# A change to a kernel

A Trainium2 kernel in raw Bass. Each change is traced through the code before it is run; then its result is given, and at the end why.

## The inputs

From the reference program:

~~~python
D_MODEL = 1024
BATCH = 1
SEQ = 1024
DEPTH = 1
DEC_BATCH = 1
DEC_SEQ = 32
PAST_LEN = 1024
CHUNK = 64
Q_BLOCK = 128
HEAD_DIM = 64
FOX_HEADS = 8
DSA_HEADS = 8
DSA_KV_HEADS = 2
IDX_HEADS = 4
IDX_DIM = 64
IDX_TOPK_MAX = 256
ROPE_THETA = 500000.0
ROT_DIM = HEAD_DIM // 4
FOX_WIDTH = FOX_HEADS * HEAD_DIM
DSA_WIDTH = DSA_HEADS * HEAD_DIM
DSA_KV_WIDTH = DSA_KV_HEADS * HEAD_DIM
MIX_WIDTH = FOX_WIDTH + DSA_WIDTH
D_FF = -(-8 * D_MODEL // (3 * 256)) * 256
ALPHA = (2 * DEPTH) ** 0.25
BETA = (8 * DEPTH) ** -0.25
LN_EPS = 1e-5
FORGET_BIAS_INIT = 3.0
IN_SIZES = (FOX_WIDTH, FOX_WIDTH, FOX_WIDTH, FOX_HEADS,
            DSA_WIDTH, DSA_KV_WIDTH, DSA_KV_WIDTH, IDX_HEADS * IDX_DIM, IDX_DIM, IDX_HEADS)
IN_WIDTH = sum(IN_SIZES)
IN_VALUE_PARTS = (2, 6)
kernel_name = "fox_dsa_hybrid_stream_step"
_drawn_inputs = setup_inputs
def setup_inputs(seed: int = 0) -> dict:
    key = jax.random.key(seed)
    ks = jax.random.split(key, 20)
    f32 = jnp.float32
    n = lambda k, s: jax.random.normal(k, s, f32)
    x_prompt = n(ks[0], (BATCH, SEQ, D_MODEL))
    x_sample = n(ks[1], (DEC_BATCH, DEC_SEQ, D_MODEL))
    cache_fox_k = n(ks[2], (DEPTH, DEC_BATCH, PAST_LEN, FOX_HEADS, HEAD_DIM))
    cache_fox_v = n(ks[3], (DEPTH, DEC_BATCH, PAST_LEN, FOX_HEADS, HEAD_DIM)) * BETA
    cache_fox_logf = jax.nn.log_sigmoid(FORGET_BIAS_INIT + n(ks[4], (DEPTH, DEC_BATCH, PAST_LEN, FOX_HEADS)))
    cache_dsa_k = n(ks[5], (DEPTH, DEC_BATCH, PAST_LEN, DSA_KV_HEADS, HEAD_DIM))
    cache_dsa_v = n(ks[6], (DEPTH, DEC_BATCH, PAST_LEN, DSA_KV_HEADS, HEAD_DIM)) * BETA
    cache_idx_k = n(ks[7], (DEPTH, DEC_BATCH, PAST_LEN, IDX_DIM))
    col_scale = jnp.concatenate([jnp.full((sz,), BETA if i in IN_VALUE_PARTS else 1.0, f32)
                                 for i, sz in enumerate(IN_SIZES)])
    w_in = n(ks[8], (DEPTH, D_MODEL, IN_WIDTH)) * D_MODEL ** -0.5 * col_scale
    b_forget = FORGET_BIAS_INIT + 0.5 * n(ks[9], (DEPTH, FOX_HEADS))
    w_out = n(ks[10], (DEPTH, MIX_WIDTH, D_MODEL)) * MIX_WIDTH ** -0.5 * BETA
    ln1_g = 1.0 + 0.05 * n(ks[11], (DEPTH, D_MODEL))
    ln1_b = 0.02 * n(ks[12], (DEPTH, D_MODEL))
    w_gate = n(ks[13], (DEPTH, D_MODEL, D_FF)) * D_MODEL ** -0.5
    w_up = n(ks[14], (DEPTH, D_MODEL, D_FF)) * D_MODEL ** -0.5 * BETA
    w_down = n(ks[15], (DEPTH, D_FF, D_MODEL)) * D_FF ** -0.5 * BETA
    ln2_g = 1.0 + 0.05 * n(ks[16], (DEPTH, D_MODEL))
    ln2_b = 0.02 * n(ks[17], (DEPTH, D_MODEL))
    return {"x_prompt": x_prompt, "x_sample": x_sample,
            "cache_fox_k": cache_fox_k, "cache_fox_v": cache_fox_v, "cache_fox_logf": cache_fox_logf,
            "cache_dsa_k": cache_dsa_k, "cache_dsa_v": cache_dsa_v, "cache_idx_k": cache_idx_k,
            "w_in": w_in, "b_forget": b_forget, "w_out": w_out, "ln1_g": ln1_g, "ln1_b": ln1_b,
            "w_gate": w_gate, "w_up": w_up, "w_down": w_down, "ln2_g": ln2_g, "ln2_b": ln2_b}
def setup_inputs(seed=0):
    import zlib
    import numpy as np
    out = dict(_drawn_inputs(seed))
    spreads = {}
    factors = {'cache_fox_k': 2.694,
     'cache_fox_logf': 8.0,
     'cache_dsa_k': 3.407,
     'cache_idx_k': 3.069,
     'ln1_b': 2.841,
     'ln2_b': 2.88}
    for name, (base, spread) in spreads.items():
        noise = np.random.default_rng([zlib.crc32(name.encode()), seed]).standard_normal(out[name].shape)
        drawn = base * np.exp(spread * noise) if base else spread * noise
        out[name] = __import__('jax').numpy.asarray(drawn.astype(out[name].dtype))
    for name, factor in factors.items():
        out[name] = (out[name] * factor).astype(out[name].dtype)
    return out
~~~

## The kernel

This version passes the check below. Parts that the changes do not touch are left out, as marked.

~~~python
import concourse.bass as bass
from concourse import mybir
F32 = mybir.dt.float32
F32R = mybir.dt.float32r
BF16 = mybir.dt.bfloat16
FP16 = mybir.dt.float16
I32 = mybir.dt.int32
I8 = mybir.dt.int8
I16 = mybir.dt.int16
U16 = mybir.dt.uint16
ALU = mybir.AluOpType
ACT = mybir.ActivationFunctionType
P = 128
D = 1024
KD = D // P
SEQ, NEW, PAST = 1024, 32, 1024
ROWS = SEQ + NEW
NT = SEQ // P
# ... lines 19 to 26 left out
D_FF = -(-8 * D // (3 * 256)) * 256
# ... lines 28 to 60 left out
class Places:
    def __init__(self, nc, start, end):
        self.nc, self.at, self.end = nc, start, end
    def __call__(self, name, shape, dt):
        n = 2 if dt in (BF16, FP16) else 4
        for s in shape[1:]:
            n *= s
        t = self.nc.alloc_sbuf_tensor_at(name, shape, dt, offset=self.at)
        self.at += -(-n // 32) * 32
        assert self.at <= self.end, (name, self.at - self.end)
        return t
def build(nc, d):
# ... lines 73 to 103 left out
    d["down_a"] = nc.dram_tensor("down_a", (7, NB, P, 4 * P), F32, kind="Internal").ap()
    d["down_w"] = nc.dram_tensor("down_w", (4, NB, P, 4 * P), F32, kind="Internal").ap()
    d["kept"] = nc.dram_tensor("kept_rows", (4, P, D), F32, kind="Internal").ap()
# ... lines 107 to 129 left out
    return sum(n for _, n in GROUPS[g][1])
# ... lines 131 to 151 left out
    for to, of in (("qT_hi", "qT_lo"), ("kT_hi", "kT_hi"), ("kT_lo", "kT_lo")):
        sp.dma_start(f32(c[to][lower, c_, cols]), f32(c[of][upper, c_, cols])).then_inc(c["stacked_odd"], 16)
def project(nc, d, c):
    from contextlib import ExitStack
    with ExitStack() as ctx:
# ... lines 157 to 220 left out
        w0_loaded, w_loaded, w_hi_done, w_lo_done = sem("w0_loaded"), sem("w_loaded"), sem("w_hi_done"), sem("w_lo_done")
# ... lines 222 to 304 left out
        def _(sp):
            def load_w(g):
                if g >= 2:
                    sp.wait_ge(w_hi_done, g)
                    sp.wait_ge(w_lo_done, g)
# ... lines 310 to 321 left out
            sp.dma_start(bf[:, :], d["b_forget"].partition_broadcast(P)).then_inc(small_loaded, 16)
# ... lines 323 to 378 left out
            sp.dma_start(c["key_bias0"][:, :], d["negc"][0].partition_broadcast(P)).then_inc(c["kb_loaded0"], 16)
# ... lines 380 to 384 left out
        def _(act):
            def split_w(g):
# ... lines 387 to 391 left out
                nc.scalar.copy(hi[:, :, 0:n], raw[:, :, 0:n]).then_inc(w_hi_done, 1)
            def copy_out(u):
# ... lines 394 to 420 left out
                nc.scalar.copy(dst, bank(u, rows, n)).then_inc(unit_out, 1)
            def index_hi():
                for t, r0, rows in TILES:
                    act.wait_ge(i_tr, t + 1)
                    src = pi[:, (t % 6) * 512:(t % 6) * 512 + 3 * P].rearrange("p (a r) -> p a r", a=3)
                    nc.scalar.copy(iT_hi[:, :, r0:r0 + rows], src[:, :, 0:rows]).then_inc(i_hi, 1)
            def planes(j):
# ... lines 428 to 431 left out
                nc.scalar.copy(lo_plane(j), halves.bitcast(U16)[:, 0:2 * L:2]).then_inc(planes_done, 1)
# ... lines 433 to 451 left out
            for k in range(KD):
# ... lines 453 to 456 left out
                nc.scalar.copy(x_hi[:, k, :], x_raw[:, k, :]).then_inc(x_hi_done, 1)
# ... lines 458 to 511 left out
        def _(pool):
# ... lines 513 to 527 left out
            def split_w(g):
# ... lines 529 to 531 left out
                nc.gpsimd.tensor_tensor(lo[:, :, 0:n], raw[:, :, 0:n], f32(hi[:, :, 0:n]), ALU.subtract)\
                    .then_inc(w_lo_done, 1)
# ... lines 534 to 585 left out
        def _(pe):
            def unit(u, ks=range(KD)):
# ... lines 588 to 590 left out
                if ks[0] == 0:
                    if u and u == OF_GROUP[g][0]:
                        pe.wait_ge(w_lo_done, g + 1)
# ... lines 594 to 671 left out
        def _(dve):
# ... lines 673 to 686 left out
            for k in range(KD):
                dve.wait_ge(x_hi_done, k + 1)
                last = nc.vector.tensor_tensor(w0_lo[:, k, :], w0_raw[:, k, :], f32(w0_hi[:, k, :]), ALU.subtract)
                if k == KD - 1:
                    last.then_inc(w_lo_done, 1)
# ... lines 692 to 814 left out
            for j0 in range(0, NSEG, 2):
# ... lines 816 to 820 left out
                for s in range(5):
                    for i, j in enumerate(pair):
# ... lines 823 to 830 left out
                        if s == 1:
                            if j == 3:
                                dve.wait_ge(w_lo_done, NG)
# ... lines 834 to 863 left out
        for i, it in enumerate(items):
# ... lines 865 to 870 left out
        return min(it.i for it in self.items if self.parts[part][0][0] < it.keys)
class Piece:
    def __init__(self, batch, part, at):
        self.batch, self.part, self.at = batch, part, at
# ... lines 875 to 914 left out
    before = list(reversed(batches[0].items))
    items = before + [it for slot in slots for it in slot.logits]
    for n, it in enumerate(items):
        it.n = n
        it.opens_area = all(o.batch is not it.batch for o in items[:n])
        it.small = it.batch.b % 2 == 1 and not it.sample
        it.after = [o for o in items[:n] if o.sample or it.sample or o.small == it.small][-1:]
# ... lines 922 to 924 left out
    for it in before:
        did += 1
        it.biased = did
# ... lines 928 to 931 left out
        for it in slot.logits:
# ... lines 933 to 952 left out
        after = batches[batch.b + 2]
# ... lines 954 to 970 left out
def attention(nc, ctx, pl, exps, scales, c, tag, batches, parts_of_steps, ahead, source, loads, pe_first, act_first, dve_first, logits, bias,
# ... lines 972 to 976 left out
    steps, slots, before, items = plan(batches, parts_of_steps, ahead)
    spread = before[1::2] if spread else []
    if spread:
        for n, it in enumerate(before):
# ... lines 981 to 1008 left out
        at = 1024 if it.small else 0
# ... lines 1010 to 1017 left out
    def _(sp):
        def load_scales(batch):
# ... lines 1020 to 1022 left out
            sp.dma_start(scales[:, :], c["scale_rows"][batch.b].partition_broadcast(P)).then_inc(scales_loaded, 16)
# ... lines 1024 to 1086 left out
        for it in before:
# ... lines 1088 to 1138 left out
        for it in before:
# ... lines 1140 to 1162 left out
    def _(pool):
        scaled = [0]
        def values(g):
            i = groups.index(g)
            if scaled[0]:
                pool.wait_ge(normed, scaled[0])
            if i >= 2:
                pool.wait_ge(pv_done, batches[closes[groups[i - 2]]].last.k + 1)
            v = source(pool, g)
            nc.gpsimd.tensor_copy(v_parts[g % 2][:, :, 0:HD], v).then_inc(v_hi_done, 1)
            pool.wait_ge(v_hi_done, i + 1)
            nc.gpsimd.tensor_tensor(v_parts[g % 2][:, :, HD:2 * HD], v, f32(v_parts[g % 2][:, :, 0:HD]),
                                    ALU.subtract).then_inc(v_lo_done, 1)
# ... lines 1176 to 1221 left out
        for it in before:
# ... lines 1223 to 1252 left out
def fox(nc, d, c):
    from contextlib import ExitStack
    with ExitStack() as ctx:
# ... lines 1256 to 1300 left out
        def load_bias(sp, h):
            sp.dma_start(key_bias[h % 2][:, :], d["negc"][h].partition_broadcast(P)).then_inc(kb_loaded[h % 2], 16)
# ... lines 1303 to 1377 left out
        def pe_between(pe, i):
            in_wait({1: 13, 3: 7}.get(i, 0))
# ... lines 1380 to 1463 left out
def dsa(nc, d, c):
    from contextlib import ExitStack
    with ExitStack() as ctx:
# ... lines 1467 to 1574 left out
        def round_k(act, i):
            x, cols = k_views(i)
            act.wait_ge(k_tr, i + 1)
            nc.scalar.copy(kT_hi[:, 0:2, cols], x).then_inc(k_hi, 1)
# ... lines 1579 to 1700 left out
        def act_beside(act, slot):
# ... lines 1702 to 1705 left out
            for k in W_ACT.get(n, ()):
                act.wait_ge(w_loaded[k % W_RAW], w_at[k % W_RAW] + 16 * (k // W_RAW + 1))
                nc.scalar.copy(w_hi[:, k, :], w_raw[k % W_RAW][:, :]).then_inc(wo_hi_done, 1)
            if n == M_FIRST:
                act.wait_ge(S["sems"]["pv_done"], batches[NT - 1].last.k + 1)
                act.wait_ge(S["sems"]["normed"], 2 * (both + 1))
                nc.scalar.copy(mT_hi[:, :, :], mT[:, :, first_cols]).then_inc(m_hi, 1)
# ... lines 1713 to 1728 left out
class Norm:
    def __init__(self, nc, pl, tag, gain, shift, loaded, signals, earlier=None):
        self.nc, self.gain, self.shift, self.loaded = nc, gain, shift, loaded
# ... lines 1732 to 1745 left out
    def moments(self, dve, t, rows, y):
        v = self.nc.vector
        v.bn_stats(self.stats[0:rows, t, 0:6], y[:, 0:512])
        self.settled(dve, v.bn_stats(self.stats[0:rows, t, 6:12], y[:, 512:D]))
# ... lines 1750 to 1768 left out
    def centred(self, dve, t, y):
        dve.wait_ge(self.loaded, 32)
        return self.nc.vector.scalar_tensor_tensor(y, y, self.mv[:, t, 0:1], self.gain[:, :], ALU.subtract, ALU.mult)
    def shifted(self, dve, t, y, cols, n):
        dve.wait_ge(self.rstd_done, self.rstd_at + n + 2)
        return self.nc.vector.scalar_tensor_tensor(y, y, self.rstd[:, t:t + 1], self.shift[:, cols], ALU.mult, ALU.add)
    def scaled(self, dve, t, rows, y, out, n):
        dve.wait_ge(self.loaded, 32)
        v = self.nc.vector
        self.settled(dve, v.scalar_tensor_tensor(y, y, self.mv[0:rows, t, 0:1], self.gain[0:rows, :], ALU.subtract,
                                                 ALU.mult))
        dve.wait_ge(self.rstd_done, self.rstd_at + n + 2)
        return v.scalar_tensor_tensor(out, y, self.rstd[0:rows, t:t + 1], self.shift[0:rows, :], ALU.mult, ALU.add)
# ... lines 1782 to 1784 left out
def mix_out(nc, d, c, sem, pp, t_rows):
# ... lines 1786 to 1788 left out
    rows_out = c["rows"] = pl("rows", [P, NT + 1, D], F32)
# ... lines 1790 to 1793 left out
    dead = Places(nc, low_at + 2 * 4 * D, low_at + W_RAW * 4 * D)
    gain, shift = dead("ln1_gain", [P, D], F32), dead("ln1_shift", [P, D], F32)
    x_row = [dead("x_row0", [P, D], F32)]
    pl = Places(nc, c["mT_hi_at"] + 4 * D, c["end"])
    x_row.append(pl("x_row1", [P, D], F32))
    pre = [pl(f"pre{s}", [P, D], F32) for s in range(2)]
    mT_s = Places(nc, c["after_mT"], c["after_mix"])("mT_sample", [P, KD, 2 * NEW], F32R)
    c["ln1_gain_at"], c["x_row0_at"] = low_at + 2 * 4 * D, low_at + 4 * 4 * D
    s_lower = Places(nc, c["end"] // 64 * 64 - 5120, c["end"])("mix_s_lower", [NEW, D], F32)
    norm = c["ln1"] = Norm(nc, pl, "ln1", gain, shift, sem("mix_ln_loaded"),
# ... lines 1804 to 1806 left out
    py = pp[:, 4:8, :].rearrange("p b n -> p (b n)")
    x_loaded, x_at = c["loaded"][5:7], c["loaded_at"][5:7]
    w_lo_done, m_hi, m_lo = c["wo_lo_done"], c["mT_hi_done"], c["mT_lo_done"]
# ... lines 1810 to 1814 left out
    def sync(sp):
# ... lines 1816 to 1824 left out
        sp.dma_start(gain[:, :], d["ln1_g"].partition_broadcast(P)).then_inc(norm.loaded, 16)
        sp.dma_start(shift[:, :], d["ln1_b"].partition_broadcast(P)).then_inc(norm.loaded, 16)
# ... lines 1827 to 1830 left out
    def tensor(pe, before_last, within_last):
        for p in range(NT):
# ... lines 1833 to 1839 left out
            for half in range(2):
                cols = slice(512 * half, 512 * half + 512)
                out = py[:, 1024 * (p % 2) + 512 * half:1024 * (p % 2) + 512 * half + 512]
                for k in range(KD):
                    if p == 0 and half == 0:
                        pe.wait_ge(w_lo_done, k + 1)
# ... lines 1846 to 1866 left out
    def scalar(act):
        def mix_hi(p):
# ... lines 1869 to 1873 left out
            high = mT_hi[p % 2] if p < NT else mT_s
            nc.scalar.copy(high[:, :, 0:rows], mT[:, :, r0:r0 + rows]).then_inc(m_hi, 1)
        mix_hi(1)
        act.wait_ge(tr_done, 1)
        nc.scalar.copy(mT[:, :, SEQ:ROWS], pt).then_inc(s_copied, 1)
        for p in range(2, NT):
# ... lines 1880 to 1882 left out
            if p == SAMPLE_AT + 1:
                act.wait_ge(product, SAMPLE_AT + 1)
                nc.scalar.copy(s_lower[:, :], ys[NEW:2 * NEW, :]).then_inc(s_copied, 1)
    order_of_places = list(range(SAMPLE_AT)) + [NT] + list(range(SAMPLE_AT, NT))
    def gpsimd(pool):
        norm.power_first()
        def mix_lo(p):
            _, r0, rows = TILES[MIX_ORDER[p]]
            pool.wait_ge(m_hi, (place_of(p) if p < NT else SAMPLE_AT) + 1)
            high, low = (mT_hi[p % 2], mT_lo[p % 2]) if p < NT else (mT_s, mT_s[:, :, NEW:2 * NEW])
            nc.gpsimd.tensor_tensor(low[:, :, 0:rows], mT[:, :, r0:r0 + rows], f32(high[:, :, 0:rows]), ALU.subtract)\
# ... lines 1894 to 1906 left out
    def vector(dve, beside):
        for n, p in enumerate(order_of_places):
# ... lines 1909 to 1917 left out
            else:
# ... lines 1919 to 1925 left out
                nc.vector.scalar_tensor_tensor(y, x_row[p % 2][:, :], ALPHA, py[:, 1024 * (p % 2):1024 * (p % 2) + D],
# ... lines 1927 to 1931 left out
NB = D_FF // (2 * P)
NF = D_FF // P
PART = ROWS // 2
PIECE = PART // 2
KH = KD // 2
SLOTS = 9
RAWS = 4
# ... lines 1939 to 1945 stand in the diff
NQ = len(SCHEME)
Q_OF = {a: q for q, (a, _, _) in enumerate(SCHEME)}
DOWN = [("A11", "B11", 0), ("A12", "B21", 0), ("S2", "T2", 4), ("S1", "T1", 0), ("S4", "B22", 0), ("S3", "T3", 4), ("A22", "T4", 0)]
A_AT = {"A11": 0, "A12": 1, "A22": 2, "S1": 3, "S2": 4, "S3": 5, "S4": 6}
W_AT = {"T1": 0, "T3": 1, "T4": 2, "T2": 3}
OPENS = [True, False, True, True, False, False, True]
# ... lines 1952 to 1957 stand in the diff
    return s + 1 - sum(1 for p in range(2, 7) if p * NB + NB - 1 < s)
def added_at(p, i, k):
    return sum(4 * len(ADDED[x]) for x in range(p)) + i * len(ADDED[p]) + k + 1
# ... lines 1961 to 1966 left out
S_HIGHS = {"first": ["B12", "B22 kept", "B11", "B21"], "T1": ["T1"], "T2": ["T2"], "rest": ["T3", "T4", "B22"]}
# ... lines 1968 to 1996 left out
def mix_and_ffn(nc, d, c):
    from contextlib import ExitStack
    with ExitStack() as ctx:
# ... lines 2000 to 2011 left out
        high = Places(nc, c["after_rows"], c["end"])
        raw_at = low.at
        raw = [low("gate_raw", [P, KD, 2 * P], F32), low("up_raw", [P, KD, 2 * P], F32)]
        a_s = low("act_sample", [P, NF, NEW], F32)
        hi, lo, slot_at = {}, {}, [0] * NQ
        for q in (1, 3, 4, 5, 0, 2, 6):
            name, place = SCHEME[q][1], middle if q < NQ - 1 else high
# ... lines 2019 to 2021 left out
        u2, u3 = middle("u2", [P, PART], F32), middle("u3", [P, PART], F32)
        ring_at = high.at
        w_hi, w_lo = [], []
# ... lines 2025 to 2030 stand in the diff
        spare_at = high.at
        p1, other = high("p1", [P, PART], F32), high("other", [P, PART], F32)
        for name, at in (("T1", [gated_at + j * 2 * D for j in range(4)]),
                         ("T2", [c["x_row0_at"], c["x_row0_at"] + 2 * D, c["ln1_gain_at"], c["ln1_gain_at"] + 2 * D])):
            t_rows[name] = [Places(nc, x, x + 2 * D)(f"rows_{name}_{j}", [P, D // 2], F32) for j, x in enumerate(at)]
# ... lines 2036 to 2043 left out
            [(1, b11), (2, t2), (3, b11 + 2 * size), (4, t2 + 2 * size), (5, t2 + 4 * size), (5, t2 + 6 * size),
             (6, t2 + 8 * size), (7, b22), (7, b22 + 2 * size)])]
        raws = [Places(nc, at, at + size)(f"down_raw{i}", [P, 3 * 4 * P], F32) for i, at in enumerate(
# ... lines 2047 to 2053 stand in the diff
        s_lower = Places(nc, spare_at, c["end"])("sample_lower", [NEW, D], F32)
        bank = {"X": 0, "Y": 2, "Z": 4, "V": 6}
        def area(name):
            return pp[:, bank[name]:bank[name] + 2, 0:PIECE]
# ... lines 2058 to 2062 left out
        w_mixed, w_hi_done, w_lo_done, product_done = sem("w_mixed"), sem("w_hi_done"), sem("w_lo_done"), sem("product_done")
        p1_copied, u2_done, u3_done = sem("p1_copied"), sem("u2_done"), sem("u3_done")
        c11_done, c22_done, c21_done, c12_done = sem("c11_done"), sem("c22_done"), sem("c21_done"), sem("c12_done")
        silu_done, times_up, s_kept, a_stored = sem("silu_done"), sem("times_up"), sem("s_kept"), sem("a_stored")
        raw_loaded, raw_at_first = c["loaded"][2:6], c["loaded_at"][2:6]
        (t_loaded, t_stored, s_stored), (t_loaded_at, t_stored_at, s_stored_at) = c["loaded"][6:9], c["loaded_at"][6:9]
        s_summed, rows_moved, t_summed = sem("s_summed"), sem("rows_moved"), sem("t_summed")
# ... lines 2070 to 2073 left out
        ln_loaded, scaled_done, y_stored = sem("ln_loaded"), sem("scaled_done"), sem("y_stored")
        norm = Norm(nc, low, "ln2", gain, shift, ln_loaded, c["ln1"].signals, c["ln1"])
# ... lines 2076 to 2078 left out
        NM = 2 * NB
        NP = NM * NQ
        def cols(t):
            if t == 4:
                return lambda x: x[:, :, :].rearrange("p k (c r) -> p k c r", c=2)[:, :, :, 2 * P:PIECE]
            at = t // 2 * PIECE + t % 2 * P
# ... lines 2085 to 2104 left out
        def of_gated(name):
            return gated[:, int(name[1]) - 1, int(name[2]) - 1, :]
        LN_ROUND = [list(range(0, 4)), list(range(4, 8))]
        @block.sync
        def _(sp):
            def load(m):
                if m >= 2:
                    sp.wait_ge(w_lo_done, NQ * (m - 1))
                b = m // 2
                sp.dma_start(raw[m % 2][:, :, :], d["w_gate" if m % 2 == 0 else "w_up"][:, b * 256:(b + 1) * 256].rearrange(
                    "(k p) n -> p k n", p=P)).then_inc(w_loaded[m % 2], 16)
            def store_a(b):
                sp.wait_ge(s_kept, b + 1)
                for name, of in (("A11", "C11"), ("A12", "C21"), ("A22", "C22")):
                    sp.dma_start(d["down_a"][A_AT[name], b].rearrange("p (c n) -> p c n", c=2), prompt(of_gated(of)))\
# ... lines 2120 to 2137 stand in the diff
                    .then_inc(t_stored, 16)
            def load_step(s):
                p, b = s // NB, s % NB
                left, right, _ = DOWN[p]
                if s >= RAWS:
                    sp.wait_ge(lo_done, s - RAWS + 1)
                else:
                    sp.wait_ge(*[(w_lo_done, NP - NQ), (product_done, NP - NQ + 3), (w_lo_done, NP), (product_done, NP - NQ + 6)][s])
                if left[0] == "S":
                    sp.wait_ge(s_stored, s_stored_at + 16 * (b + 1))
                else:
                    sp.wait_ge(a_stored, 48 * (b + 1))
                raw, loaded = raws[s % RAWS], raw_loaded[s % RAWS]
                sp.dma_start(raw[:, 0:4 * P], d["down_a"][A_AT[left], b]).then_inc(loaded, 16)
                if wide(s):
                    f = 2 * b + p
                    sp.dma_start(raw[:, 4 * P:12 * P], d["w_down"][f * P:(f + 1) * P, :]).then_inc(loaded, 16)
                elif right == "B22":
                    f = 2 * b + 1
                    sp.dma_start(raw[:, 4 * P:8 * P], d["w_down"][f * P:(f + 1) * P, 512:D]).then_inc(loaded, 16)
                else:
                    sp.wait_ge(t_stored, t_stored_at + 32 * (b + 1))
                    sp.dma_start(raw[:, 4 * P:8 * P], d["down_w"][W_AT[right], b]).then_inc(loaded, 16)
            def store_rows(t, n):
                _, r0, rows = TILES[t]
                sp.wait_ge(scaled_done, n + 1)
                sp.dma_start(d["y"][r0:r0 + rows, :], y[0:rows, t, :]).then_inc(y_stored, 16)
            mix_sync(sp)
            load(0)
# ... lines 2167 to 2205 stand in the diff
                store_rows(t, 5 + i)
            for i, t in enumerate(LN_ROUND[1][2:]):
                for half in range(2):
# ... lines 2209 to 2213 left out
        def _(pe):
            def transposes(name, j):
# ... lines 2216 to 2225 left out
                rows = {"B11": y[:, t, 0:512], "B21": y[:, t, 512:D], "B22": y[:, t + 4, 512:D]}[name] if name[0] == "B" \
# ... lines 2227 to 2243 left out
            def products(n, q, chunks=(0, 1), ks=range(KH)):
                _, name, to = SCHEME[q]
                opens = q in (0, 1, 3, 5)
                for k in ks:
                    wh, wl = w_hi[n % 2][:, k, :], w_lo[n % 2][:, k, :]
                    for i, (l, x) in enumerate([(wh, hi), (wh, lo), (wl, hi)]):
                        for ch in chunks:
                            mm = nc.tensor.matmul(pp[:, bank[to] + ch, 0:PIECE], l, x[name][:, k, ch * PIECE:(ch + 1) * PIECE],
# ... lines 2252 to 2256 left out
            pe.wait_ge(w_lo_done, 1)
# ... lines 2258 to 2267 left out
            pe.wait_ge(w_lo_done, 2)
# ... lines 2269 to 2275 left out
            pe.wait_ge(w_lo_done, 3)
# ... lines 2277 to 2280 left out
            pe.wait_ge(w_lo_done, 4)
# ... lines 2282 to 2288 left out
            pe.wait_ge(w_lo_done, 5)
# ... lines 2290 to 2297 left out
            pe.wait_ge(w_lo_done, 6)
            pe.wait_ge(h_lo, lowered_at("T4", 3))
            products(5, 5).then_inc(product_done, 1)
            pe.wait_ge(w_lo_done, 7)
            pe.wait_ge(c22_done, 1)
            products(6, 6).then_inc(product_done, 1)
            for m in range(1, NM):
                for q in range(NQ):
                    n = m * NQ + q
                    pe.wait_ge(w_lo_done, n + 1)
                    if q == 0:
                        if m % 2:
                            pe.wait_ge(silu_done, 4 * (m // 2) + 1)
                        else:
                            pe.wait_ge(c11_done, m // 2)
# ... lines 2313 to 2328 left out
            def before_tile(p, i):
                if p == 0:
                    pe.wait_ge(*((c11_done, NB) if i < 2 else (u3_done, NM)))
                elif p == 1:
                    pe.wait_ge(added, added_at(0, i, 2))
                elif p == 2:
                    pe.wait_ge(*((c12_done, NM) if i < 2 else (sample_out, 3)))
# ... lines 2336 to 2339 left out
            def tile_product(s, i):
                p, b = s // NB, s % NB
# ... lines 2342 to 2347 left out
                mm = nc.tensor.matmul(out, ls[:, rows], hs[:, cols], start=False, stop=b == NB - 1, skip_group_check=True)
                if b == NB - 1:
# ... lines 2350 to 2352 left out
            def sample_product(s):
                p, b = s // NB, s % NB
                hs, ls = slot(s)
                f = 2 * b + p
                if s == 0:
                    pe.wait_ge(c21_done, NM)
                    pe.wait_ge(pair_lo, 1)
                for half in range(2):
# ... lines 2361 to 2363 left out
                    mm = nc.tensor.matmul(pp[0:NEW, 6 + half, :], a_pair[:, f, 0:NEW], ls[:, cols], start=False,
                                          stop=s == 2 * NB - 1, skip_group_check=True)
                mm.then_inc(use_done, 1)
            samples = list(range(2 * NB))
            for p in range(7):
                first, late = p * NB, (p + 1) * NB - TILE_BY_TILE[p]
# ... lines 2370 to 2376 left out
                for i in range(4):
                    for s in range(late, first + NB):
# ... lines 2379 to 2381 left out
                while p == 0 and samples[0] < NB:
                    sample_product(samples.pop(0))
        @block.scalar
        def _(act):
            def split(n):
# ... lines 2387 to 2398 left out
                nc.scalar.copy(w_hi[n % 2][:, :, :], weight(m, name)).then_inc(w_hi_done, 1)
            def silu(b, name, i):
                if name == "C11":
                    act.wait_ge(product_done, 2 * b * NQ + at_of(2 * b, 2) + 1)
                    if b >= 1:
                        act.wait_ge(a_stored, 48 * b)
# ... lines 2405 to 2411 left out
            def highs(name, j):
# ... lines 2413 to 2415 left out
                nc.scalar.copy(cols_of(j)(hi[name]), bank_area(name, j)).then_inc(h_hi, 1)
            def sample_highs(part):
                if part == "first":
                    act.wait_ge(h_tr, transposed("S", "first"))
                    nc.scalar.copy(s_sum("T4"), s_block("B12")).then_inc(h_hi, 1)
                    nc.scalar.copy(s_sum("B22"), s_block("B22")).then_inc(h_hi, 1)
                    for of in ("B11", "B21"):
                        nc.scalar.copy(s_cols(hi[of]), s_block(of)).then_inc(h_hi, 1)
# ... lines 2424 to 2426 left out
                for name in S_HIGHS[part]:
                    nc.scalar.copy(s_cols(hi[name]), s_sum(name)).then_inc(h_hi, 1)
            def keep_p1(m):
                act.wait_ge(product_done, m * NQ + 1)
# ... lines 2431 to 2436 stand in the diff
            for x in COPIED[len(EARLY):]:
                highs(*x)
                if x == ("T2", 0):
# ... lines 2440 to 2456 left out
            for m in range(1, NM):
                for q in range(NQ):
                    n = m * NQ + q
                    if q == 0:
                        keep_p1(m)
# ... lines 2462 to 2468 stand in the diff
                        elif q == 6:
                            silu(m // 2, "C21", 2)
                    elif q == 0:
                        silu(m // 2, "C12", 3)
            def split_step(s):
# ... lines 2474 to 2477 left out
                if before < 0:
                    act.wait_ge(product_done, NP - NQ + after)
                elif before % NB == NB - 1 and not wide(before):
                    act.wait_ge(tile_done, 4 * (before // NB + 1))
                else:
                    act.wait_ge(use_done, uses_up_to(before))
# ... lines 2484 to 2490 stand in the diff
                elif s == S_OUT:
                    act.wait_ge(use_done, 2 * NB)
                    act.wait_ge(c12_done, NM)
                    nc.scalar.copy(s_lower[:, :].rearrange("p (h n) -> p h n", h=2), pp[NEW:2 * NEW, 6:8, :])\
# ... lines 2495 to 2500 left out
        def _(pool):
            mix_gpsimd(pool)
            def split(n):
                m, q = n // NQ, order(n // NQ)[n % NQ]
                if n == 0:
                    pool.wait_ge(pre_done, NT + 1)
                pool.wait_ge(w_hi_done, n + 1)
                nc.gpsimd.tensor_tensor(w_lo[n % 2][:, :, :], weight(m, SCHEME[q][0]), f32(w_hi[n % 2][:, :, :]),
# ... lines 2509 to 2519 stand in the diff
                nc.gpsimd.tensor_tensor(of_gated(name), of_gated(name), other[:, :], ALU.mult).then_inc(times_up, 1)
            def differences(name, j):
                t = TILE_ORDER[j]
                left, right = {"T2": (y[:, t + 4, 512:D], t_rows["T1"][j]), "T3": (y[:, t + 4, 512:D], y[:, t + 4, 0:512]),
                               "T4": (t_rows["T2"][j], y[:, t, 512:D])}[name]
# ... lines 2525 to 2556 left out
            for m in range(1, NM):
                for q in range(NQ):
                    n = m * NQ + q
                    b = m // 2
                    if n + 2 < NP:
# ... lines 2562 to 2568 left out
            last_of(NB - 1)
            for n, t in enumerate([NT] + LN_ROUND[0]):
                norm.root(pool, t, TILES[t][2], n)
            for n, t in enumerate(LN_ROUND[1]):
                norm.root(pool, t, P, 5 + n)
                if n < 2:
                    pool.wait_ge(times_rstd, n + 1)
                    nc.gpsimd.tensor_tensor(y[:, t, :], y[:, t, :], shift[:, :], ALU.add).then_inc(scaled_done, 1)
        @block.vector
        def _(dve):
            def mix_weights(m, names):
                dve.wait_ge(w_loaded[m % 2], w_at[m % 2] + 16 * (m // 2 + 1))
                for name in names:
                    if m >= 1:
                        dve.wait_ge(w_lo_done, NQ * (m - 1) + at_of(m - 1, Q_OF[name]) + 1)
                    x, z, op = {"S1": ("A21", "A22", ALU.add), "S2": ("S1", "A11", ALU.subtract),
                                "S3": ("A11", "A21", ALU.subtract), "S4": ("A12", "S2", ALU.subtract)}[name]
                    if name in ("S2", "S4"):
# ... lines 2587 to 2589 left out
                n = 12 * P if wide(s) else 8 * P
                _, hs, ls = slots[s % SLOTS]
                dve.wait_ge(hi_done, s + 1)
                nc.vector.tensor_tensor(ls[:, 0:n], raws[s % RAWS][:, 0:n], f32(hs[:, 0:n]), ALU.subtract).then_inc(lo_done, 1)
# ... lines 2594 to 2605 stand in the diff
                                                            (part(4), a12, part(2), ALU.subtract))):
                    if i >= 2:
                        dve.wait_ge(s_summed, 4 * b + 2 * i - 3)
                    nc.vector.tensor_tensor(out, left, right, op).then_inc(s_summed, 1)
            def sum_weights(n):
                dve.wait_ge(t_loaded, t_loaded_at + 32 * (n + 1))
                b11, b12, b21, b22 = (t_parts[n % 2][:, i, :] for i in range(4))
                for i, (out, left, right) in enumerate(((b11, b12, b11), (b12, b22, b12), (b22, b22, b11), (b21, b22, b21))):
                    if i >= 2:
                        dve.wait_ge(t_summed, 4 * n + i)
                    nc.vector.tensor_tensor(out, left, right, ALU.subtract).then_inc(t_summed, 1)
# ... lines 2617 to 2644 left out
            def early_lows():
                for x in EARLY:
                    lows(*x)
                    if x == ("B11", 2):
                        mix_weights(0, ("S1",))
            mix_vector(dve, early_lows)
            for x in LOWERED[len(EARLY):]:
# ... lines 2652 to 2654 left out
                elif x == ("S", "rest"):
                    mix_weights(0, ("S3", "S4"))
                elif x == ("T3", 1):
                    second_sum(0)
            for m in range(NM):
# ... lines 2660 to 2667 stand in the diff
                    nc.vector.tensor_tensor(two(of_gated("C11")), two(of_gated("C11")), area("X"), ALU.mult)\
# ... lines 2669 to 2676 stand in the diff
                if not up and b >= 1:
                    dve.wait_ge(a_stored, 48 * b)
                if up and b >= 1:
# ... lines 2680 to 2685 stand in the diff
                if up:
                    dve.wait_ge(times_up, 3 * b + 1)
                nc.vector.tensor_tensor(two(other[:, :] if up else of_gated("C21")), two(u3[:, :]), area("V"), ALU.subtract)\
                    .then_inc(c21_done, 1)
                if m == NM - 1:
# ... lines 2691 to 2696 stand in the diff
                nc.vector.tensor_tensor(two(other[:, :] if up else of_gated("C12")), area("Z"), two(u2[:, :]), ALU.add)\
                    .then_inc(c12_done, 1)
# ... lines 2699 to 2705 stand in the diff
                    if before is None:
                        ins = nc.vector.scalar_tensor_tensor(o, o, ALPHA, new, ALU.mult, ALU.add)
                    else:
# ... lines 2709 to 2714 left out
            def add_samples():
                o = y[0:NEW, NT, :].rearrange("p (h n) -> p h n", h=2)
                dve.wait_ge(use_done, 2 * NB)
# ... lines 2718 to 2733 left out
            for s in range(2, STEPS):
                lower_step(s)
                if s == 3:
                    dve.wait_ge(pair_hi, 1)
                    nc.vector.tensor_tensor(a_pair[:, :, NEW:2 * NEW], a_s[:, :, :], f32(a_pair[:, :, 0:NEW]), ALU.subtract)\
# ... lines 2739 to 2746 stand in the diff
                elif s == S_OUT:
                    add_samples()
                elif s == S_OUT + 1:
                    add_lower()
                elif s == S_SCALE:
                    scale_rows(NT, 0)
                elif s == 4 * NB + 3:
                    for i in range(4):
                        add(3, i)
                for p, at in ((1, S_SCALE + 1), (2, 3 * NB + 4), (4, 5 * NB + 3)):
# ... lines 2757 to 2764 left out
                if 5 * NB + 5 <= s and (s - 5 * NB) % 2 and (s - 5 * NB - 5) // 2 < 4:
                    i = (s - 5 * NB - 5) // 2
# ... lines 2767 to 2778 left out
_OUTS = {"y": (ROWS, D), "fkT": (FOX_H * HD, ROWS), "fv": (ROWS, FOX_H * HD), "logf": (ROWS, FOX_H),
         "dk": (ROWS, KV_H * HD), "dv": (ROWS, KV_H * HD), "ik": (ROWS, HD)}
_SCRATCH = {"dq": (ROWS, DSA_H * HD), "negc": (FOX_H, SEQ), "bias_s": (FOX_H, KEYS_S)}
def kernel(**inputs):
# ... lines 2783 to 2791 left out
    arrays = {
        "x": x, "xT": x.T, "cos": tiled(np.cos(ang)), "sin": tiled(np.sin(ang)),
        "w_in": i["w_in"][0], "b_forget": i["b_forget"][0], "w_out": i["w_out"][0],
        "ln1_g": i["ln1_g"][0], "ln1_b": i["ln1_b"][0], "ln2_g": i["ln2_g"][0], "ln2_b": i["ln2_b"][0],
# ... lines 2796 to 2818 left out
~~~

## The check

Each version is built for the chip and then run in the instruction-level simulator with its race detector on. The run must end, and the outputs must be finite and agree with the reference within bounds. A version can fail by a data race, a semaphore race, a deadlock, NaN or inf, wrong values, a read of memory that it has not written, or a refusal by the build. The simulator fills memory that was never written with NaN and refuses most reads of bytes that still belong to an earlier tile. The race detector takes semaphore waits and drains, with what follows from them, as order. Queue order serves between TensorE's matmuls and transposes, except in the row-tile case below; on another engine it does not order a compute instruction's write after an earlier compute instruction's read, whatever the distance. It also counts as data races, when nothing orders them, two engines on one PSUM bank and 32-partition quadrant, reads included; two matmuls from different row tiles of one tiling mode into one bank and quadrant; and two Pool instructions in which different Q7 cores both read or both write the same 16 partitions, the cores being counted from each operand's start partition. A wait on an engine's compute instruction covers its earlier compute instructions. Most reads of SBUF or PSUM bytes last written under another tensor's name are refused, padding included.

## Change 1, to the kernel above

~~~diff
--- before.py
+++ after.py
@@ -1939,7 +1939,7 @@
 LATE = 6
 SAMPLES_FROM = 4
 S_OUT = 2 * NB + 3
-S_SCALE = S_OUT + 3
+S_SCALE = S_OUT + 5
 TILE_ORDER = [1, 2, 3, 0]
 SCHEME = [("A11", "B11", "X"), ("S2", "T2", "Y"), ("A12", "B21", "X"), ("S1", "T1", "Z"), ("S3", "T3", "Y"),
           ("A22", "T4", "V"), ("S4", "B22", "Z")]
@@ -1952,6 +1952,11 @@
 TILE_BY_TILE = [4, 0, 0, 3, 0, 0, LATE]
 ADDED = [[(0, 1), (4, 0), (4, 1)], [(0, 0)], [(0, 1)], [(4, 1)], [(0, 1)], [(4, 0), (4, 1)], [(4, 0)]]
 STEPS = 7 * NB
+T_TWICE = (5, 9, 13, 17)
+T_OF = {}
+for _m in range(3, 2 * NB - 1):
+    _n = sum(len(x) for x in T_OF.values())
+    T_OF[_m] = range(_n, _n + 1 + (_m in T_TWICE))
 def wide(s):
     return s < 2 * NB
 def uses_up_to(s):
@@ -2025,6 +2030,7 @@
         for s in range(2):
             w_hi.append(high(f"w_hi{s}", [P, KH, P], F32R))
             w_lo.append(high(f"w_lo{s}", [P, KH, P], F32R))
+        mixed_at = high.at
         mixed = {n: high(f"w_{n}", [P, KH, P], F32) for n in ("S1", "S2", "S3", "S4")}
         gated_at = high.at
         gated = high("gated", [P, 2, 2, PART], F32)
@@ -2047,7 +2053,8 @@
             [raw_at, b11 + 4 * size, raw_at + 4 * KD * 2 * P, t2 + 10 * size])]
         kept_at = c["rows_at"] + 4 * 4 * D
         t_parts = [Places(nc, x, x + 4 * D)(f"down_t{i}", [P, 4, 2 * P], F32) for i, x in enumerate((kept_at, kept_at + 4 * D))]
-        s_parts = Places(nc, kept_at + 8 * D, kept_at + 16 * D)("down_s", [P, 4, 4 * P], F32)
+        s_parts = [Places(nc, kept_at + 8 * D, kept_at + 16 * D)("down_s", [P, 4, 4 * P], F32),
+                   Places(nc, mixed_at, mixed_at + 8 * D)("down_s_last", [P, 4, 4 * P], F32)]
         at = Places(nc, gated_at, spare_at)
         gain, shift = at("ln2_gain", [P, D], F32), at("ln2_shift", [P, D], F32)
         a_pair = Places(nc, sums_at, c["after_mix"])("act_sample_pair", [P, NF, 2 * NEW], F32R)
@@ -2120,18 +2127,21 @@
                         .then_inc(a_stored, 16)
             def store_s(b):
                 sp.wait_ge(s_summed, 4 * (b + 1))
-                sp.dma_start(d["down_a"][A_AT["S1"]:A_AT["S4"] + 1, b].rearrange("i p n -> p i n"), s_parts[:, :, :])\
+                sp.dma_start(d["down_a"][A_AT["S1"]:A_AT["S4"] + 1, b].rearrange("i p n -> p i n"),
+                             s_parts[b == NB - 1][:, :, :])\
                     .then_inc(s_stored, 16)
             def load_t(n):
                 if n < 2:
                     sp.wait_ge(rows_moved, 16)
                 else:
-                    sp.wait_ge(t_stored, t_stored_at + 16 * (n - 1))
+                    sp.wait_ge(t_stored, t_stored_at + 16 * t_issued[0])
                 b, at = n // 2, n % 2 * 2 * P
                 for f in range(2):
                     rows = d["w_down"][(2 * b + f) * P:(2 * b + f + 1) * P, :].rearrange("p (h n) -> p h n", h=2)
                     sp.dma_start(t_parts[n % 2][:, 2 * f:2 * f + 2, :], rows[:, :, at:at + 2 * P]).then_inc(t_loaded, 16)
+            t_issued = [0]
             def store_t(n):
+                t_issued[0] += 1
                 sp.wait_ge(t_summed, 4 * (n + 1))
                 b, at = n // 2, n % 2 * 2 * P
                 sp.dma_start(d["down_w"][:, b, :, at:at + 2 * P].rearrange("i p n -> p i n"), t_parts[n % 2][:, :, :])\
@@ -2167,39 +2177,35 @@
             sp.wait_ge(h_tr, transposed("T4", 3))
             load(1)
             sp.dma_start(d["kept"].rearrange("t p n -> p t n"), y[:, 4:NT, :]).then_inc(rows_moved, 16)
-            for b in range(NB):
-                if b >= 1:
-                    store_a(b - 1)
-                    store_s(b - 1)
-                load_t(2 * b)
-                if b >= 1:
-                    store_t(2 * b - 1)
-                if b < NB - 1:
-                    load(2 * b + 2)
-                else:
-                    load_step(0)
-                load_t(2 * b + 1)
-                store_t(2 * b)
-                if b < NB - 1:
-                    load(2 * b + 3)
+            for m in range(NM):
+                if m % 2 == 0 and m:
+                    store_a(m // 2 - 1)
+                    store_s(m // 2 - 1)
+                for n in T_OF.get(m, ()):
+                    store_t(n)
+                for n in T_OF.get(m + 1, ()):
+                    load_t(n)
+                if m + 2 < NM:
+                    load(m + 2)
+            sp.wait_ge(s_stored, s_stored_at + 16 * (NB - 1))
+            sp.dma_start(y[:, 6:NT, :], d["kept"][2:4].rearrange("t p n -> p t n")).then_inc(rows_moved, 16)
+            sp.wait_ge(t_stored, t_stored_at + 16 * NM)
+            load_step(0)
+            sp.dma_start(y[:, 4:6, :], d["kept"][0:2].rearrange("t p n -> p t n")).then_inc(rows_moved, 16)
             for s in range(1, 6):
                 load_step(s)
             store_a(NB - 1)
             load_step(6)
             store_s(NB - 1)
             load_step(7)
-            store_t(NM - 1)
-            sp.wait_ge(t_stored, t_stored_at + 16 * NM)
-            sp.wait_ge(s_stored, s_stored_at + 16 * NB)
-            sp.dma_start(y[:, 4:NT, :], d["kept"].rearrange("t p n -> p t n")).then_inc(rows_moved, 16)
-            sp.wait_ge(a_stored, 48 * NB)
-            sp.dma_start(gain[:, :], d["ln2_g"].partition_broadcast(P)).then_inc(ln_loaded, 16)
-            sp.dma_start(shift[:, :], d["ln2_b"].partition_broadcast(P)).then_inc(ln_loaded, 16)
-            stored = {S_SCALE + 2: (NT, 0)}
             for s in range(8, STEPS):
                 load_step(s)
-                if s in stored:
-                    store_rows(*stored[s])
+                if s == S_OUT + 2:
+                    sp.dma_start(gain[:, :], d["ln2_g"].partition_broadcast(P)).then_inc(ln_loaded, 16)
+                elif s == S_OUT + 3:
+                    sp.dma_start(shift[:, :], d["ln2_b"].partition_broadcast(P)).then_inc(ln_loaded, 16)
+                elif s == S_SCALE + 5:
+                    store_rows(NT, 0)
             for i in range(4):
                 store_rows(i, 1 + i)
             for i, t in enumerate(LN_ROUND[1][:2]):
@@ -2431,6 +2437,12 @@
                 if m >= 1:
                     act.wait_ge(u3_done, m)
                 nc.scalar.copy(two(p1[:, :]), area("X")).then_inc(p1_copied, 1)
+            def keep_samples(b):
+                act.wait_ge(times_up, 3 * b + 3)
+                act.wait_ge(c11_done, b + 1)
+                nc.scalar.copy(
+                    a_s[:, 2 * b:2 * b + 2, :].rearrange("p f (h c r) -> p (f h) c r", h=2, c=2),
+                    gated[:, :, :, :].rearrange("p f h (c r) -> p (f h) c r", c=2)[:, :, :, 2 * P:PIECE]).then_inc(s_kept, 1)
             for x in EARLY:
                 highs(*x)
             split(0)
@@ -2462,7 +2474,9 @@
                     if n + 2 < NP:
                         split(n + 2)
                     if m % 2 == 0:
-                        if q == 4:
+                        if q == 0:
+                            keep_samples(m // 2 - 1)
+                        elif q == 4:
                             silu(m // 2, "C11", 0)
                         elif q == 5:
                             silu(m // 2, "C22", 1)
@@ -2484,7 +2498,9 @@
                 nc.scalar.copy(hs[:, 0:n], raws[s % RAWS][:, 0:n]).then_inc(hi_done, 1)
             for s in range(STEPS):
                 split_step(s)
-                if s == 3:
+                if s == 2:
+                    keep_samples(NB - 1)
+                elif s == 3:
                     act.wait_ge(s_kept, NB)
                     act.wait_ge(c12_done, NM)
                     nc.scalar.copy(a_pair[:, :, 0:NEW], a_s[:, :, :]).then_inc(pair_hi, 1)
@@ -2509,11 +2525,6 @@
                                         ALU.subtract).then_inc(w_lo_done, 1)
             def last_of(b):
                 times(b, "C12", 2)
-                pool.wait_ge(times_up, 3 * b + 3)
-                pool.wait_ge(c11_done, b + 1)
-                nc.gpsimd.tensor_copy(
-                    a_s[:, 2 * b:2 * b + 2, :].rearrange("p f (h c r) -> p (f h) c r", h=2, c=2),
-                    gated[:, :, :, :].rearrange("p f h (c r) -> p (f h) c r", c=2)[:, :, :, 2 * P:PIECE]).then_inc(s_kept, 1)
             def times(b, name, i):
                 pool.wait_ge({"C22": c22_done, "C21": c21_done, "C12": c12_done}[name], 2 * b + 2)
                 pool.wait_ge(silu_done, 4 * b + 4)
@@ -2594,12 +2605,14 @@
             def sum_activations(b):
                 dve.wait_ge(times_up, 3 * (b + 1))
                 dve.wait_ge(c11_done, b + 1)
-                if b >= 1:
+                if b == NB - 1:
+                    dve.wait_ge(w_lo_done, NP)
+                elif b >= 1:
                     dve.wait_ge(s_stored, s_stored_at + 16 * b)
                 else:
                     dve.wait_ge(rows_moved, 16)
                 def part(i):
-                    return s_parts[:, i - 1, :].rearrange("p (c n) -> p c n", c=2)
+                    return s_parts[b == NB - 1][:, i - 1, :].rearrange("p (c n) -> p c n", c=2)
                 a11, a12, a21, a22 = (prompt(of_gated(x)) for x in ("C11", "C21", "C12", "C22"))
                 for i, (out, left, right, op) in enumerate(((part(1), a21, a22, ALU.add), (part(3), a11, a21, ALU.subtract),
                                                             (part(2), part(1), a11, ALU.subtract),
@@ -2660,8 +2673,6 @@
                 up, b, n = m % 2, m // 2, m * NQ
                 if m:
                     second_sum(m)
-                if m and not up:
-                    sum_activations(b - 1)
                 if up:
                     dve.wait_ge(silu_done, 4 * b + 1)
                     dve.wait_ge(product_done, n + 3)
@@ -2669,8 +2680,8 @@
                         .then_inc(c11_done, 1)
                 if m and m + 1 < NM:
                     mix_weights(m + 1, ("S1", "S2", "S3"))
-                if m:
-                    sum_weights(m - 1)
+                if m and not up:
+                    sum_activations(b - 1)
                 dve.wait_ge(product_done, n + 5)
                 nc.vector.tensor_tensor(two(u3[:, :]), area("Y"), two(p1[:, :]), ALU.add).then_inc(u3_done, 1)
                 dve.wait_ge(u3_done, m + 1)
@@ -2680,6 +2691,8 @@
                     dve.wait_ge(times_up, 3 * b)
                 nc.vector.tensor_tensor(two(other[:, :] if up else of_gated("C22")), area("Z"), two(u3[:, :]), ALU.add)\
                     .then_inc(c22_done, 1)
+                for x in T_OF.get(m, ())[:1]:
+                    sum_weights(x)
                 if m == NM - 1:
                     lower_step(0)
                 dve.wait_ge(product_done, n + 6)
@@ -2691,6 +2704,8 @@
                     lower_step(1)
                 if m + 1 < NM:
                     mix_weights(m + 1, ("S4",) if m else ("S1", "S2", "S3", "S4"))
+                for x in T_OF.get(m, ())[1:]:
+                    sum_weights(x)
                 dve.wait_ge(product_done, n + 7)
                 if up:
                     dve.wait_ge(times_up, 3 * b + 2)
@@ -2699,7 +2714,7 @@
             def add(p, i):
                 dve.wait_ge(tile_done, 4 * p + i + 1)
                 if p == 0:
-                    dve.wait_ge(rows_moved, 32)
+                    dve.wait_ge(rows_moved, 48)
                 for k, (t0, half) in enumerate(ADDED[p]):
                     o, new = y[:, t0 + i, 512 * half:512 * half + 512], pp[:, DOWN[p][2] + i, :]
                     before = added_before(p, (t0, half))
@@ -2739,8 +2754,6 @@
                         .then_inc(pair_lo, 1)
                 elif s == 4:
                     sum_activations(NB - 1)
-                elif s == 5:
-                    sum_weights(NM - 1)
                 elif s == NB + 3:
                     for i in range(4):
                         add(0, i)
~~~

### Trace

1. Hunks in order.
- `S_SCALE` goes from `S_OUT + 3` to `S_OUT + 5`.
- `T_OF` spreads the 22 weight sums over phases m = 3 to 20.
- `mixed_at` is recorded, and `s_parts` becomes two tensors, the second over `mixed`.
- `store_s` picks a tensor, and `load_t` waits for `t_issued` stores.
- The sync queue's main loop, the restores of `y[:, 4:NT]` and the loads of gain and shift are reordered.
- `keep_samples` moves the `a_s` copy from Pool to ScalarE.
- DVE: `sum_activations` and `sum_weights` move, and the `rows_moved` wait becomes 48.

2. Constants. `D_FF` = 2816, so NB = 11, NM = 22, NQ = 7, NP = 154, `S_OUT` = 25 and `S_SCALE` = 30. `T_OF` covers 18 phases with four doubled: 3:[0], 4:[1], 5:[2,3], 6:[4], 7:[5], 8:[6], 9:[7,8], ..., 17:[17,18], 18:[19], 19:[20], 20:[21]. All 22 sums occur once and in order, so `t_summed` counts stay `4 * (n + 1)`. `range` slices `[:1]` and `[1:]` are legal, and so are those of `()`.

3. Can `load_t` overwrite bytes still being stored? Iteration m=2 issues load 0. m=3 issues store 0 and load 1. m=4 issues store 1, then loads 2 and 3 waiting for `t_stored` 32. m=5 issues stores 2 and 3, then load 4 waiting for 64. m=8 has stores 0 to 6 done, then loads 7 and 8; load 8 needs store 6. The last is load 21 at m=19, after store 20. The wait is always for every store issued, so no partial count is used, and each store waited on `t_summed` first. `t_issued = [0]` is bound before the first call.

4. Do the doubled loads break `t_loaded`? Loads 2 and 3 put four DMAs on one semaphore, and `sum_weights(2)` waits for `t_loaded_at + 32 * 3` while load 3 may be adding. The Trainium skill's DMA page warns that two DMAs in flight on one semaphore can satisfy the earlier one's wait, so this is a real suspicion. In the removed loop, `load_t(2 * b)` was followed by `load(2 * b + 2)` and `load_t(2 * b + 1)`, with no wait on `t_loaded`. `mix_weights(m + 1)` then waited for `load(2 * b + 2)` before `sum_weights(2 * b)`. There too, the second load could add to `t_loaded` before the wait for the first. That ordering relation was therefore equally unguarded in the version that passed. What differs is the distance: the loads are now back to back. The printed lines do not order them, so this stays open as the main semaphore risk.

5. Is there a cycle between the sync queue and DVE? Phase m of DVE needs `load(m+1)` and the loads of `T_OF[m]`, both issued at sync iteration m-1. That iteration waits for stores of `T_OF[m-1]`, `w_lo_done` 7m and, when m-1 is even, `s_summed`; all come from phase m-1. At m even, `store_a` needs `s_kept` and `store_s` needs `sum_activations(b - 1)`, which now runs before DVE's `a_stored` wait. At m=20, store 21 needs `sum_weights(21)`, in that same phase. No cycle appears.

6. `keep_samples(b)` runs on ScalarE at phase 2b+2, q=0, after `split(n + 2)`. It waits for `times_up` 3b+3, hence for Pool's `last_of(b)`. If Pool reached `last_of` only after `split` for a later q, it would need a `w_hi_done` that ScalarE has not issued. The line calling `last_of` inside Pool's loop is left out, so its q cannot be checked. With q=0 Pool needs only `split(7m + 2)`, already issued by ScalarE. `times` needs `c12_done` from DVE's previous phase, which is independent of this one.

7. The copy's operands: `a_s[:, 2b:2b+2, :]` is 2 by 32 and views as (4, 2, 8). The source columns 256 to 263 of each 264 give the same shape. Both are SBUF, legal for ScalarE. The next writers of `gated` are `silu` C11 and DVE's C22 write; both wait for `a_stored` 48b, which follows `s_kept`. The last call at s=2 precedes `act.wait_ge(s_kept, NB)` at s=3. DVE's read of `a_s` waits for `pair_hi`. At s=2 ScalarE waits for `times_up` 33, hence `c12_done` 22. DVE's phase 21 needs only `hi_done` 1 and 2 for `lower_step(0)` and `(1)`, given by s=0 and s=1, so this closes.

8. `down_s_last`: 4·512·4 = 8192 bytes. `mixed` holds four tensors of 4·128·4 = 2048 bytes, also 8192, so the bound is met exactly. Before writing, DVE does `dve.wait_ge(w_lo_done, NP)`, which covers Pool's reads. Pool waits on `w_hi_done`, covering ScalarE's reads. DVE writes the parts before `store_s(10)` reads them under the same name. Do down-pass slots overlap it? The printed slots sit at `b11`, `t2` and `b22`. Two slots of 12288 bytes from `b22` reach 24576, past B22's 16896 by 7680. If B22 is followed by the `w_hi`/`w_lo` ring of 8192 bytes, they end before `mixed`. The start lines are partly left out.

9. Restores. `y[:, 6:NT]` is the old `s_parts`; `s_stored` 160 covers stores 0 to 9, exactly those issued. `sum_activations(10)` writes elsewhere. `y[:, 4:6]` holds `t_parts`; `t_stored` 352 covers all 22 stores. The `kept` slices [2:4] and [0:2] match. `add(0)` waits for 48 = 16 + 16 + 16, the full total. The DRAM write of `kept` was waited for by `load_t(0)`.

10. Removed wait `a_stored, 48 * NB`: gain and shift overlay `gated`. They now follow `load_step(27)` and `(28)`, and `load_step(10)` and `(21)` already waited for 48·11 on this queue. DVE's reads of `gated` close through `store_s(10)`'s `s_summed` 44, and ScalarE's through `store_a(10)`'s `s_kept` 11. `scale_rows` at step 30 waits for both loads; `load_step(28)` needs only `lo_done` 25.

11. The later `add(1)`, from step 31: PE's product 3 begins at step 33 on banks 0 to 3. DVE's steps near 31 to 34 need slots last used by steps 22 to 25, which are in product 2, so no cycle is seen. `store_rows(NT, 0)` after `load_step(35)` follows step 30.

12. Removed waits at the end: `load_step` still waits for `s_stored` 16(b+1) for S operands. `load_step(0)` still waits for `w_lo_done` 147 before overwriting the gate buffer.

13. Weighing: no certain fault was found. The riskiest new access is `down_s_last` over `mixed`, closed by `dve.wait_ge(w_lo_done, NP)`. The remaining risks are `t_loaded` shared by adjacent loads and the unseen place of `last_of`. The forecast is a pass, with a semaphore race as the likeliest failure.

Verdict before the run: it passes the check (chance of passing: 69 in 100).

### Result

The version passed the check.

## Why change 1 passed

A near version failed with a semaphore race:

~~~text
SemaphoreRace: SP (I-9284) waits for semaphore $107 loaded7 >= 96, which can be met by SP (I-9280) (incremented it to 96) and also by SP (I-9282) (incremented it to 112): on hardware the wait may pass after either.
~~~

From that version to this one:

~~~diff
--- before.py
+++ after.py
@@ -2135,10 +2135,12 @@
                     sp.wait_ge(rows_moved, 16)
                 else:
-                    sp.wait_ge(t_stored, t_stored_at + 16 * (n - 1))
+                    sp.wait_ge(t_stored, t_stored_at + 16 * t_issued[0])
                 b, at = n // 2, n % 2 * 2 * P
                 for f in range(2):
                     rows = d["w_down"][(2 * b + f) * P:(2 * b + f + 1) * P, :].rearrange("p (h n) -> p h n", h=2)
                     sp.dma_start(t_parts[n % 2][:, 2 * f:2 * f + 2, :], rows[:, :, at:at + 2 * P]).then_inc(t_loaded, 16)
+            t_issued = [0]
             def store_t(n):
+                t_issued[0] += 1
                 sp.wait_ge(t_summed, 4 * (n + 1))
                 b, at = n // 2, n % 2 * 2 * P
~~~

It could most easily have broken where weight-sum stores became doubled. At m=5 the sync queue issues stores 2 and 3 back to back, then load 4 into `t_parts[0]`, which store 2 reads. `sp.wait_ge(t_stored, t_stored_at + 16 * t_issued[0])` waits for every store issued (64 above the base), so no in-flight increment is left over.

The near version waited `16 * (n - 1)`, 48 for load 4, with store 3 also in flight. `t_stored` is `c["loaded"][7]`, matching `loaded7`. The message names no store; the close ids I-9280 and I-9282 fit stores 2 and 3, giving 96 and 112 over a base of 48, likely. Load 2 in that version escapes: store 1's `t_summed` wait follows DVE's wait for `load(5)`, issued after store 0, so under the check the count of 16 was already met.

The deciding rule comes from the message: a wait must not be one that either of two increments can meet when the one it does not count is ordered after neither the wait nor the increments it counts. The Trainium skill's DMA page agrees: with two DMAs on one semaphore, later completions can fill an earlier one's count.

The trace in hindsight. Step 3 decided it; its counts (32 at loads 2 and 3, 64 at load 4) recount correctly. Step 4 is false: "equally unguarded" and "The printed lines do not order them". In phase 5, `mix_weights(m + 1, ...)` waits for `load(6)`, which the queue issues after loads 2 and 3, before `sum_weights(2)`; under the check that wait covers these two earlier loads of the same queue here, so both loads are ordered. For `b < NB - 1` the removed loop was covered likewise: `load(2 * b + 2)` followed `load_t(2 * b)`. The pass settles that doubt for the check only; the DMA page denies FIFO completion, so the pass does not show that the chip orders these loads. Step 13 carries the same doubt. Step 6 rested on the left-out `last_of` call and step 8 on left-out slot starts; the pass settles both for the check.

To carry over. When a loop's DMAs on one semaphore are regrouped so that two go out together, recount each wait against the number issued by then, and check whether another wait already covers the earlier one.
